# A change to a kernel

A Trainium2 kernel in Tile. Each change is traced through the code before it is run; then its result is given, and at the end why.

## The inputs

From the reference program:

~~~python
D_MODEL = 1024
BATCH = 1
SEQ = 1024
DEPTH = 2
HEAD_DIM = 64
GRID_W = 64
Q_BLOCK = 128
ROPE_THETA = 10000.0
EPS = 1e-6
FORGET_FLOOR = 1e-6
A_HEADS = 6
A_KV_HEADS = 2
B_HEADS = 6
B_QK_DIM = HEAD_DIM // 2
C_HEADS = 4
C_KEY_DIM = 64
C_VAL_DIM = 64
C_CHUNK = 64
A_WIDTH = A_HEADS * HEAD_DIM
B_WIDTH = B_HEADS * HEAD_DIM
C_WIDTH = C_HEADS * C_VAL_DIM
MIX_WIDTH = A_WIDTH + B_WIDTH + C_WIDTH
IN_SIZES = [A_HEADS * HEAD_DIM, A_KV_HEADS * HEAD_DIM, A_KV_HEADS * HEAD_DIM,
            B_HEADS * 2 * B_QK_DIM, B_HEADS * 2 * B_QK_DIM, B_HEADS * HEAD_DIM,
            C_HEADS * C_KEY_DIM, C_HEADS * C_KEY_DIM, C_HEADS * C_KEY_DIM,
            C_HEADS * C_VAL_DIM, C_HEADS * C_VAL_DIM]
IN_TOTAL = sum(IN_SIZES)
D_FF = 4 * D_MODEL
kernel_name = "hymba_style_bidir_hybrid_encoder"
_first_inputs = setup_inputs
_narrow_inputs = setup_inputs
~~~

The reference program's inputs, by name, type and shape:

~~~text
x: float32 [1, 1024, 1024]
c: float32 [1, 1024]
w_mod: float32 [2, 1024, 6144]
b_mod: float32 [2, 6144]
w_in: float32 [2, 1024, 3072]
a_qk_norm: float32 [2, 2, 64]
diff_lambda: float32 [2, 4, 32]
diff_subln: float32 [2, 64]
hgrn_lower_bounds: float32 [2, 256]
hgrn_norm: float32 [2, 64]
w_out: float32 [2, 1024, 1024]
w_ff1: float32 [2, 1024, 4096]
w_ff2: float32 [2, 4096, 1024]
final_norm: float32 [1024]
~~~

## The kernel

This version passes the check below. Parts that the changes do not touch are left out, as marked.

~~~python
import math
from contextlib import ExitStack
import numpy as np
import concourse.bass as bass
import concourse.tile as tile
from concourse import mybir
from concourse._compat import with_exitstack
F32 = mybir.dt.float32
F32R = mybir.dt.float32r
I32 = mybir.dt.int32
AF = mybir.ActivationFunctionType
ALU = mybir.AluOpType
AX = mybir.AxisListType
PSUM = bass.MemoryType.PSUM
DRAM = bass.MemoryType.DRAM
P = 128
D = 1024
S = 1024
KT = D // P
HALF = 512
NFF = 4 * D // P
DEPTH = 2
EPS = 1e-6
FORGET_FLOOR = 1e-6
TINY = 1e-37
CH = 128
NCH = S // CH
LEVELS = (128, 64, 32, 16)
MID = 8
QSCALE = 2.0 ** -24
CSEQ = "fofsffosffsf"
XAT, SAT = 4, 7
NIN = 4
MB = 9
LH = 8
OPRE = 6
DEFER = (False, False)
MODAUX = 0
MACT = ()
OPN = (((0, 3, 6), False, (1, 3, 5)), ((), False, ()))
TAILW = 256
LAG = 99
NEARLY = 2
FINPE = ()
ONPE = ()
LOPOOL = ((), ())
START1 = (True, (0, 2, 4, 6), False)
NIP = ()
ZB = 0
FORD = "xawn"
HP = {"C": 1000, "in": 1000, "post": 1000, "start": 3000, "start1": 1200}
ORDER = """b0 m lm v0 m B00 v1 bk1 m bq1 m bk2 B10 bq2 B20 ak lb m aq0 aq1
aq2 m ff m fb A00 A10 m ci A20 cq0 cg0 cq1 cg1 A21 C A01 A11 B01 B21 B11"""
RAWA = 1
BPOOL = ((1, 1, 1), (1, 1, 1))
MWB = 2
STB = 2
QSTB, KSTB, PB, PTB, T2B, WB, NB, RAWF, WFB = 4, 2, 3, 6, 6, 3, 3, 2, 4
NLEV = len(LEVELS)
SWAP16 = [(i + 16) % 32 for i in range(32)]
T_AQ, T_AK, T_BQ, T_BK, T_CQ, T_CG = 0, 3, 4, 7, 10, 12
G_V0, G_V1, G_FF, G_FB, G_CI = 0, 1, 2, 3, 4
def rope_tables():
    inv = np.float32(10000.0) ** (-np.arange(0, 32, 2, dtype=np.float32) / np.float32(32))
    t = np.arange(S)
    row = (t // 64).astype(np.float32)[:, None] * inv[None, :]
    col = (t % 64).astype(np.float32)[:, None] * inv[None, :]
    one = t.astype(np.float32)[:, None] * inv[None, :]
    out = np.zeros((4, P, S), np.float32)
    for p in range(P):
        sgn = np.float32(-1.0 if (p % 32) < 16 else 1.0)
        a = (row if (p % 64) < 32 else col)[:, p % 16]
        b = one[:, p % 16]
        out[0, p], out[1, p] = np.cos(a), sgn * np.sin(a)
        out[2, p], out[3, p] = np.cos(b), sgn * np.sin(b)
    return out
def halves(L):
    u = np.arange(CH)
    first = u % L < L // 2
    return u[first], u[~first]
def scan_tables():
    r = np.arange(CH)
    kcols, qcols = [], []
    m = np.zeros((2, CH, NLEV + 2, CH), np.float32)
    for i, L in enumerate(LEVELS):
        for u in range(CH):
            bd = (u // L) * L + L // 2
            if u >= bd:
                m[0, (r >= bd) & (r <= u), i, u] = 1
                m[1, (r >= bd) & (r < u), i, u] = 1
            else:
                m[0, (r > u) & (r < bd), i, u] = 1
                m[1, (r >= u) & (r < bd), i, u] = 1
    for u in range(CH):
        bd = (u // MID) * MID + MID // 2
        if u >= bd:
            m[0, (r >= bd) & (r <= u), NLEV, u] = 1
            m[1, (r >= bd) & (r < u), NLEV, u] = -1
        else:
            m[0, (r > u) & (r < bd), NLEV, u] = -1
            m[1, (r >= u) & (r < bd), NLEV, u] = 1
        m[0, r <= u, NLEV + 1, u] = 1
        m[1, r >= u, NLEV + 1, u] = 1
    eye = np.eye(CH, dtype=np.float32)
    scm, sck = [], []
    for d in range(2):
        hv = [halves(L) for L in LEVELS]
        kc = [m[d, :, i, hv[i][d]].T for i in range(NLEV)]
        qc = [m[d, :, i, hv[i][1 - d]].T for i in range(NLEV)]
        scm.append(np.concatenate(kc + [-m[d, :, NLEV]] + qc + [m[d, :, NLEV], m[d, :, NLEV + 1]], 1))
        sck.append(np.concatenate([eye[:, hv[i][d]] for i in range(NLEV)] + [eye], 1))
    tri = np.stack([(r[:, None] > r[None, :]), (r[:, None] < r[None, :])]).astype(np.float32)
    lev = np.zeros((CH, NLEV + 2, CH), np.int32)
    for i, L in enumerate(LEVELS):
        lev[:, i, :] = (r[:, None] // L == r[None, :] // L) & (r[:, None] // (L // 2) != r[None, :] // (L // 2))
    lev[:, NLEV, :] = (r[:, None] // MID == r[None, :] // MID) & (r[:, None] > r[None, :])
    lev[:, NLEV + 1, :] = r[:, None] == r[None, :]
    return np.stack(scm), np.stack(sck), tri, lev
def const_arrays():
    ident = np.eye(P, dtype=np.float32)
    ones = np.ones((P, P), np.float32)
    b = np.arange(P) // 64
    bones = (b[:, None] == b[None, :]).astype(np.float32)
    r = np.arange(8)[:, None, None]
    sel = (r == 4 * (np.arange(P)[None, None, :] // 64) + np.arange(4)[None, :, None]).astype(np.float32)
    m, mk, tri, lev = scan_tables()
    return {
        "cst": np.ascontiguousarray(np.stack([ident, ones, bones])),
        "sel": sel,
        "rope": rope_tables(),
        "scm": m,
        "sct": tri,
        "sck": mk,
        "scl": lev,
    }
@with_exitstack
def tile_hybrid_encoder(ctx: ExitStack, tc: tile.TileContext, I, out, depth=DEPTH, dbg=None):
    nc = tc.nc
    dma = nc.sync.dma_start
    from contextlib import nullcontext
    def hp(k):
        return tc.high_priority(offset=HP[k]) if k in HP else nullcontext()
    nc.scalar.preload_act_table_set("natural_log_exp_and_others")
    dram = ctx.enter_context(tc.tile_pool(name="dram", bufs=1, space=DRAM))
    const = ctx.enter_context(tc.tile_pool(name="const", bufs=1, side="left"))
    psmm = ctx.enter_context(tc.tile_pool(name="psmm", bufs=2, space=PSUM))
    psS = ctx.enter_context(tc.tile_pool(name="psS", bufs=2, space=PSUM))
    psx = ctx.enter_context(tc.tile_pool(name="psx", bufs=2, space=PSUM))
    def mmt():
        return psmm.tile([P, HALF], F32, name="mm", tag="mm")
    def auxt():
        return psx.tile([P, HALF], F32, name="aux", tag="aux")
    def big():
        return psS.tile([P, S], F32, name="S", tag="S")
    cst = const.tile([P, 3, P], F32, name="cst")
    ident, ones, bones = cst[:, 0, :], cst[:, 1, :], cst[:, 2, :]
    sel = const.tile([8, 4, P], F32, name="sel")
    fing = const.tile([P, KT], F32, name="fing")
    modc = [const.tile([P, 48], F32, name=f"modc{l}") for l in range(depth)]
    def load_constants():
        dma(cst, I["cst"].rearrange("i p n -> p i n"))
        dma(modc[0], I["b_mod"][0])
        dma(sel, I["sel"])
        dma(fing, I["fin"])
        for l in range(1, depth):
            dma(modc[l], I["b_mod"][l])
    def sigmoid_parts(pool, z, n, tag, bufs=None):
        a = pool.tile([P, n], F32, name="sg_a", tag=tag, bufs=bufs)
        nc.scalar.activation(a, z, AF.Abs)
        nc.scalar.activation(a, a, AF.Exp, scale=-1.0)
        nc.scalar.activation(a, a, AF.Ln, bias=1.0)
        nc.vector.scalar_tensor_tensor(a, z, 0.0, a, op0=ALU.min, op1=ALU.subtract)
        return a
    cond = const.tile([P, KT], F32, name="cond")
    cin = const.tile([P, KT], F32, name="cin")
    with hp("start"):
        dma(cin, I["cT"])
        ls = sigmoid_parts(const, cin, KT, "ls_c", None)
        nc.scalar.activation(cond, ls, AF.Exp)
        nc.vector.tensor_mul(cond, cond, cin)
    def modulation(l, pool, pieces, on_act):
        for pc_ in pieces:
            acc = pool.tile([P, HALF], F32, name="macc", tag="macc", bufs=1)
            for kt in range(KT):
                w = pool.tile([P, HALF], F32, name="mw", tag="mw", bufs=MWB)
                dma(w, I["w_mod"][l, kt * P:(kt + 1) * P, pc_ * HALF:(pc_ + 1) * HALF])
                c = cond[:, kt:kt + 1]
                if on_act:
                    if kt == 0:
                        nc.scalar.activation(acc, w, AF.Copy, scale=c)
                    else:
                        nc.scalar.activation(w, w, AF.Copy, scale=c)
                        nc.gpsimd.tensor_add(acc, acc, w)
                elif kt == 0:
                    nc.vector.tensor_scalar_mul(acc, w, c)
                else:
                    nc.vector.scalar_tensor_tensor(acc, w, c, acc, op0=ALU.mult, op1=ALU.add)
            mod_pending.append((l, pc_, acc))
            if not DEFER[l]:
                modulation_sums()
    def modulation_sums():
        while mod_pending:
            l, pc_, acc = mod_pending.pop(0)
            with hp("mod"):
                ps = (mmt, auxt)[MODAUX]()
                for j in range(4):
                    nc.tensor.matmul(ps[:, j:j + 1], acc[:, j * P:(j + 1) * P], ones[:, 0:1], start=True, stop=True)
            m = modc[l][:, pc_ * 4:pc_ * 4 + 4]
            nc.vector.tensor_add(m, m, ps[:, 0:4])
            if pc_ // 2 in (1, 4):
                nc.vector.tensor_scalar_add(m, m, 1.0)
    mod_pending = []
    def modulation_start(l, pool, hook):
        cw = pool.tile([P, KT, 15], F32, name="cw", tag="cw", bufs=1)
        nc.gpsimd.memset(cw, 0.0)
        nc.vector.tensor_copy(cw[:, :, 7:8], cond.unsqueeze(2))
        acc = pool.tile([P, D], F32, name="macc0", tag="macc0", bufs=1)
        ps = auxt()
        for kt in range(KT):
            hook(kt)
            w1, w0 = [pool.tile([P, D], F32, name="mw8", tag="mw8", bufs=MB) for _ in range(2)]
            ks = slice(kt * P, (kt + 1) * P)
            dma(w1, I["w_mod"][l, ks, D:2 * D])
            dma(w0, I["w_mod"][l, ks, 0:D])
            if kt == 0:
                nc.vector.tensor_scalar_mul(acc, w1, cond[:, 0:1])
            else:
                nc.vector.scalar_tensor_tensor(acc, w1, cond[:, kt:kt + 1], acc, op0=ALU.mult, op1=ALU.add)
            for j in range(KT):
                nc.tensor.matmul(ps[0:8, 0:P], cw[:, kt, 7 - j:15 - j], w0[:, j * P:(j + 1) * P],
                                 start=kt == 0 and j == 0, stop=kt == KT - 1 and j == KT - 1)
        hook(KT)
        rows = pool.tile([8, P], F32, name="mrow", tag="mrow", bufs=1)
        nc.scalar.copy(rows, ps[0:8, 0:P])
        pt = auxt()
        for j in range(KT):
            nc.tensor.matmul(pt[:, 8 + j:9 + j], acc[:, j * P:(j + 1) * P], ones[:, 0:1], start=True, stop=True)
        nc.tensor.transpose(pt[:, 0:8], rows, ident[0:8, 0:8])
        m = modc[l][:, 0:16]
# ... lines 240 to 242 left out
    def wunit(pool, src):
        if isinstance(pool, list):
            pool.append(pool.pop(0))
            pool = pool[-1]
        raw = pool.tile([P, D], F32, name="w_raw", tag="w_raw", bufs=raw_bufs[0])
        dma(raw, src)
        hi = pool.tile([P, D], F32R, name="w_hi", tag="w_hi")
        nc.scalar.copy(hi, raw)
        lo = pool.tile([P, D], F32R, name="w_lo", tag="w_lo")
        nc.gpsimd.tensor_sub(lo, raw, hi.bitcast(F32))
        return hi, lo
    def mm3(ps, wh, wl, ah, al, first, last):
        nc.tensor.matmul(ps, wh, ah, start=first, stop=False)
        nc.tensor.matmul(ps, wh, al, start=False, stop=False)
        nc.tensor.matmul(ps, wl, ah, start=False, stop=last)
    def split(dst_hi, dst_lo, src, eng=None):
        nc.scalar.copy(dst_hi, src)
        (eng or nc.gpsimd).tensor_sub(dst_lo, src, dst_hi.bitcast(F32))
    def rstd_tile(ps, scale, m, y, t, eng, eps=EPS):
        nc.vector.tensor_scalar(m, ps, -0.5 * scale, -0.5 * eps, op0=ALU.mult, op1=ALU.add)
        nc.scalar.activation(y, m, AF.Ln, scale=-2.0)
        nc.scalar.activation(y, y, AF.Exp, scale=-0.5)
        nc.scalar.activation(t, y, AF.Square)
        eng.tensor_mul(t, t, m)
        nc.vector.scalar_tensor_tensor(y, t, 1.5, y, op0=ALU.add, op1=ALU.mult)
        return y
    def norm_tiles(pool):
        return (pool.tile([P, HALF], F32, name="n_acc", tag="n2"), pool.tile([P, HALF], F32, name="n_y", tag="n_y", bufs=1),
                pool.tile([P, HALF], F32, name="n_t2", tag="n2"))
    def norm_stats(pool, xh, pst, sqtag="n2", on_pe=False, cs=slice(0, HALF), tiles=None, pooladd=()):
        if tiles is None:
            acc = pool.tile([P, HALF], F32, name="n_acc", tag="n2")
# ... lines 275 to 277 left out
        for j in range(KT):
            sq = acc
            if j > 0:
                sq = pool.tile([P, HALF], F32, name="n_sq", tag=sqtag, bufs=2 if sqtag == "ffr" else None)[:, cs]
# ... lines 282 to 284 left out
            elif j > 0:
                (nc.gpsimd if j in pooladd else nc.vector).tensor_add(acc, acc, sq)
        if not on_pe:
            nc.tensor.matmul(ps, ones, acc, start=True, stop=True)
        if tiles is None:
            y = pool.tile([P, HALF], F32, name="n_y", tag="n_y", bufs=1)
            t = pool.tile([P, HALF], F32, name="n_t2", tag="n2")
        return rstd_tile(ps, 1.0 / D, acc, y[:, cs], t[:, cs], nc.vector)
    def norm_out(hpool):
        return [hpool.tile([P, KT, HALF], F32R, name=n, tag="h") for n in ("h_hi", "h_lo")]
    def norm_apply(pool, hpool, xh, y, l, which, inplace, onpool=(), cs=slice(0, HALF), dst=None):
        sh, sc = modc[l][:, 24 * which:24 * which + 8], modc[l][:, 24 * which + 8:24 * which + 16]
        hi, lo = dst or norm_out(hpool)
        for j in range(KT):
            x, h, o = xh[j][:, cs], hi[:, j, cs], lo[:, j, cs]
            t = x if inplace else pool.tile([P, HALF], F32, name="n_t", tag="n2")[:, cs]
# ... lines 301 to 314 left out
    def norm_mod(pool, hpool, xh, l, which, pst, inplace, onpool=(), on_pe=False, pooladd=()):
        return norm_apply(pool, hpool, xh, norm_stats(pool, xh, pst, on_pe=on_pe, pooladd=pooladd), l, which, inplace, onpool)
    def dt_(name, shape):
        return dram.tile(shape, F32, name=name)
# ... lines 319 to 321 left out
    for l in range(depth):
        s = Scr()
        s.x = [[dt_(f"x{l}_{j}_{i}", [P, HALF]) for i in range(2)] for j in range(KT)]
        s.aq = [dt_(f"aq{l}_{j}", [2, P, S]) for j in range(3)]
        s.ak = dt_(f"ak{l}", [2, P, S])
        s.bq = [dt_(f"bq{l}_{j}", [2, P, S]) for j in range(3)]
        s.bk = [dt_(f"bk{l}_{j}", [2, P, S]) for j in range(3)]
# ... lines 329 to 335 left out
    def proj_feat(h, wts):
        ps = mmt()
        hi, lo = h
        for kt in range(KT):
            wh, wl = wts[0][:, kt * P:(kt + 1) * P], wts[1][:, kt * P:(kt + 1) * P]
            mm3(ps, wh, wl, hi[:, kt, :], lo[:, kt, :], kt == 0, kt == KT - 1)
        return ps
# ... lines 343 to 355 left out
    def rope_store(tp, z, sh, cosT, sinT, hs, dst):
        nc.vector.stream_shuffle(sh, z, SWAP16)
        nc.gpsimd.tensor_mul(sh, sh, sinT[:, hs])
        nc.gpsimd.tensor_mul(z, z, cosT[:, hs])
        nc.vector.tensor_add(z, z, sh)
        hi = tp.tile([P, HALF], F32R, name="r_hi", tag="thi", bufs=2)
        lo = tp.tile([P, HALF], F32R, name="r_lo", tag="tlo", bufs=2)
        split(hi, lo, z)
        dma(dst[0, :, hs], hi.bitcast(F32))
        dma(dst[1, :, hs], lo.bitcast(F32))
    def a_post(tp, pt, ps, gcol, cosT, sinT, half, dst):
        hs = slice(half * HALF, (half + 1) * HALF)
        z = tp.tile([P, HALF], F32, name="z", tag="t2")
        nc.scalar.copy(z, ps)
        sq = tp.tile([P, HALF], F32, name="zsq", tag="t2")
# ... lines 371 to 373 left out
        y = tp.tile([P, HALF], F32, name="zy", tag="t2")
        t = tp.tile([P, HALF], F32, name="zt", tag="t2")
# ... lines 376 to 378 left out
    def b_post(tp, zp, ps, scale, cosT, sinT, half, dst):
        hs = slice(half * HALF, (half + 1) * HALF)
        z = zp.tile([P, HALF], F32, name="z", tag="t2")
        nc.scalar.activation(z, ps, AF.Copy, scale=scale)
        t = tp.tile([P, HALF], F32, name="zt", tag="t2")
        rope_store(tp, z, t, cosT, sinT, hs, dst)
    def v_post(tp, ps, tt, heads, s):
        hd = tp.tile([P, 4, 2, 64], F32, name="v_st", tag="st", bufs=STB)
        nc.scalar.copy(hd.rearrange("p h t c -> p t h c"), ps.rearrange("p (t h c) -> p t h c", t=2, h=4))
        for k, h in enumerate(heads):
            dma(s.v[h][:, tt:tt + 2, :], hd[:, k])
    def sm_scores(qs, ks, sl):
        sp = big()
        for hh in range(2):
            for i, q in enumerate(qs):
                nc.tensor.matmul(sp[:, hh * HALF:(hh + 1) * HALF], q[:, sl], ks[:, hh * HALF:(hh + 1) * HALF],
                                 start=i == 0, stop=i == len(qs) - 1)
        return sp
    def sm_exp(ap, sp, nm, z):
        nc.vector.tensor_reduce(nm, sp, axis=AX.X, op=ALU.max, negate=True)
        p = ap["P"].tile([P, S], F32, name="pr", tag="pr")
        nc.scalar.activation(p, sp, AF.Exp, bias=nm, accum_out=z)
        return p
    def token_rows(ap, rr, func, scale, bank):
        nc.tensor.transpose(bank[0:8, 0:P], rr, ident)
        rt = ap["tp"].tile([8, P], F32, name="rt", tag="rt", bufs=1)
        nc.scalar.activation(rt, bank[0:8, 0:P], func, scale=scale)
        return rt
    def transpose_out(p, pt, qb, engines):
        for g in range(2):
            tp = auxt()
            for j in range(4):
                kt = g * 4 + j
                nc.tensor.transpose(tp[:, j * P:(j + 1) * P], p[:, kt * P:(kt + 1) * P], ident)
            engines[g](pt[g][:, :, qb * P:(qb + 1) * P], tp.rearrange("p (j q) -> p j q", j=4))
    def pv(vt, pts, o, hp):
        ps = auxt()
        for kt in range(KT):
            for c in range(2):
                nc.tensor.matmul(ps[64 * c:64 * c + 64, 0:256], vt[:, kt, :], pts[c][kt // 4][:, kt % 4, :],
                                 start=kt == 0, stop=kt == KT - 1)
        nc.scalar.copy(o[64 * hp:64 * hp + 64, 0:256], ps[0:64, 0:256])
        nc.vector.tensor_copy(o[64 * hp:64 * hp + 64, 256:512], ps[64:128, 0:256])
    def load_v(ap, s, h):
        vt = ap["V"].tile([P, KT, 64], F32, name="vt", tag="vt")
        dma(vt, s.v[h])
        return vt
    def o_store(tp, o, cs, l, row, hq):
        n = 256
        hi = tp.tile([P, n], F32R, name="o_hi", tag="ahi", bufs=1)
        lo = tp.tile([P, n], F32R, name="o_lo", tag="alo", bufs=1)
        split(hi, lo, o[:, cs])
        ds = slice(hq * HALF + cs.start, hq * HALF + cs.stop)
        dma(scr[l].o[row][0, :, ds], hi.bitcast(F32))
        dma(scr[l].o[row][1, :, ds], lo.bitcast(F32))
    def pt_tiles(ap):
        return [ap["PT"].tile([P, 4, 256], F32, name="pt", tag="pt", bufs=PTB) for _ in range(2)]
    def attention_a(ap, l, heads, hq):
        s = scr[l]
        hs = slice(hq * HALF, (hq + 1) * HALF)
        for h in heads:
            g = h // 3
            if ap.get("ag") != (g, hq):
                ap["ag"] = (g, hq)
                ks = ap["kst"].tile([P, S], F32R, name="ks", tag="kst")
                for i in range(2):
                    dma(ks.bitcast(F32)[64 * i:64 * i + 64, :], s.ak[i, g * 64:(g + 1) * 64, :])
                ap["ak"], ap["av"] = ks, load_v(ap, s, g)
            ks, vt = ap["ak"], ap["av"]
            if h % 2 == 0:
                ap["o"] = ap["O"].tile([P, HALF], F32, name="o", tag="o")
                ap["rr"] = ap["sm"].tile([P, 8], F32, name="rr", tag="rr", bufs=2)
# ... lines 451 to 453 left out
            for i in range(2):
                q = ap["qst"].tile([P, HALF], F32R, name="qs", tag="qst")
# ... lines 456 to 459 left out
            for qp in range(2):
                pts.append(pt_tiles(ap))
                for qb in range(2):
                    b = 2 * qp + qb
                    c = (h % 2) * 4 + b
                    col = ap["sm"].tile([P, 4], F32, name="col", tag="col")
# ... lines 466 to 480 left out
    def attention_b(ap, l, lamc, subg, heads, hq):
        s = scr[l]
        hs = slice(hq * HALF, (hq + 1) * HALF)
        for h in heads:
            if h % 2 == 0:
                ap["o"] = ap["O"].tile([P, HALF], F32, name="o", tag="o")
                ap["rr"] = ap["sm"].tile([P, 8], F32, name="rr", tag="rr", bufs=2)
# ... lines 488 to 490 left out
            for c in range(2):
                r0 = ((2 * h + c) % 4) * 32
                ks = ap["kst"].tile([P, S], F32R, name="ks", tag="kst")
                qs = ap["qst"].tile([P, HALF], F32R, name="qs", tag="qst")
# ... lines 495 to 501 left out
            for qp in range(2):
                pts.append(pt_tiles(ap))
                for qb in range(2):
# ... lines 505 to 507 left out
                    col = ap["sm"].tile([P, 4], F32, name="col", tag="col")
# ... lines 509 to 525 left out
            if h % 2 == 1:
                tp = ap["tp"]
                rt = token_rows(ap, rr, AF.Square, math.sqrt(64 * EPS), auxt())
                for q in range(2):
                    cs = slice(q * 256, q * 256 + 256)
                    sq, y, t = [tp.tile([P, 256], F32, name="oq", tag="at1", bufs=3) for _ in range(3)]
# ... lines 532 to 540 left out
    def silu_store(tp, ps, half, dst, scale):
        hs = slice(half * HALF, (half + 1) * HALF)
        z = tp.tile([P, HALF], F32, name="z", tag="t2")
        nc.scalar.copy(z, ps)
        a = sigmoid_parts(tp, z, HALF, "t2")
        nc.scalar.activation(a, a, AF.Exp)
        nc.vector.scalar_tensor_tensor(z, z, scale, a, op0=ALU.mult, op1=ALU.mult)
        dma(dst[:, hs], z)
    def gates_store(tp, ps, tt, d, s, lb, lolb):
        n = HALF
        z = tp.tile([P, n], F32, name="z", tag="t2")
        nc.scalar.copy(z, ps)
        a = sigmoid_parts(tp, z, n, "t2")
        def two(t):
            return t.rearrange("p (t c) -> p t c", t=2)
        def bc(t):
            return t.unsqueeze(1).to_broadcast([P, 2, 256])
        nc.vector.tensor_add(two(a), two(a), bc(lolb))
        nc.vector.tensor_sub(z, a, z)
        nc.scalar.activation(a, a, AF.Exp)
        nc.vector.tensor_add(two(a), two(a), bc(lb))
        nc.vector.tensor_scalar_max(a, a, FORGET_FLOOR)
        nc.scalar.activation(a, a, AF.Ln)
        for i, t in enumerate((a, z)):
            st = tp.tile([P, 2, 2, 2, P], F32R, name="g_st", tag="st", bufs=STB)
# ... lines 566 to 570 left out
    def scan_c(cf, cp, l, hgain, fronts_done):
        s = scr[l]
        NC = I["scm"].shape[2]
        NK = I["sck"].shape[2]
        LB = 64 * NLEV
        def rounded(name, src, n):
            t = cf.tile([P, 2, n], F32R, name=name, tag=name, bufs=1)
            for d in range(2):
                ld = cf.tile([P, n], F32, name="c_ld", tag="lf2")
                dma(ld, src[d])
                nc.vector.tensor_copy(t[:, d, :], ld)
            return t
# ... lines 583 to 586 left out
        onr = cf.tile([P, 2], F32R, name="onr", tag="onr", bufs=1)
        nc.vector.tensor_copy(onr, ones[:, 0:2])
        scl = cp.tile([P, NLEV + 2, P], I32, name="scl", tag="scl", bufs=1)
        dma(scl, I["scl"])
        st = cp.tile([P, 2, 2, NCH, P], F32, name="st", tag="st", bufs=1)
        nc.gpsimd.memset(st.rearrange("p a b c e -> p (a b c e)"), 0.0)
        dg = cp.tile([P, 2, 2, P], F32, name="dg", tag="dg", bufs=1)
        nc.gpsimd.memset(dg.rearrange("p a b t -> p (a b t)"), 0.0)
        for i in range(NCH - 1):
            ch = (i, NCH - 1 - i)
            lf = cf.tile([P, 2, 2, 4, P], F32R, name="lf1", tag="lf2")
            vv = cp.tile([P, 2, 2, P], F32, name="vv1", tag="vp2")
# ... lines 599 to 613 left out
            ex = cf.tile([P, 2, 2, P], F32, name="ex1", tag="ex1", bufs=2)
            nc.scalar.activation(ex.rearrange("p a b c -> p (a b c)"), es, AF.Exp)
            lam = cf.tile([P, 8], F32, name="lam1", tag="lam1")
# ... lines 617 to 631 left out
        NT = 2 * CH
        eng = nc.gpsimd
        def front(pr, c0, res):
            tsl = slice(c0 * CH, c0 * CH + NT)
            lf = cf.tile([P, 2, 2, 4, P], F32R, name="lf2", tag="lf2")
            dma(lf.bitcast(F32).rearrange("p c d h n -> p c (d h n)"),
                s.lf[pr][c0:c0 + 2].rearrange("c p d h n -> p c (d h n)"))
            vp = cp.tile([P, 2, 2, P], F32, name="vp2", tag="vp2")
# ... lines 640 to 644 left out
            qt = cf.tile([P, NT], F32, name="q2", tag="q2")
            dma(qt, s.cq[pr][:, tsl])
            gt = cp.tile([P, NT], F32, name="g2", tag="g2")
            dma(gt, s.cg[pr][:, tsl])
            K = cp.tile([P, NLEV, NT], F32, name="K", tag="K")
            Q = cp.tile([P, NLEV, 2, 2, 64], F32, name="Q", tag="Q")
            Km = cp.tile([P, 2, NT], F32, name="Km", tag="Km")
            Qm = cp.tile([P, 2, 2, NT], F32, name="Qm", tag="Qm")
# ... lines 653 to 680 left out
        def scores(res):
            pr, c0, tsl, vp, gt, K, Q, Km, Qm = res
            A = cp.tile([P, 2, 2, P], F32, name="A", tag="A")
            def score(pairs):
                sp = [mmt(), mmt()]
                for i, (k, q) in enumerate(pairs):
                    for c in range(2):
                        for h in range(2):
                            hs = slice(64 * h, 64 * h + 64)
                            o = (2 * i + c) * P
                            nc.tensor.matmul(sp[h][:, o:o + P], k(hs, c), q(hs, c), start=True, stop=True)
                return [t.rearrange("p (i c t) -> p i c t", i=2, c=2) for t in sp]
            def natural(t, i):
                hf = LEVELS[i] // 2
                return lambda hs, c: t[hs, i, :, c, :].rearrange("p x (b l) -> p b x l", l=hf)
            def mid(t):
                return lambda hs, c: t[hs, c * CH:(c + 1) * CH]
            def bc(i):
                return scl[:, i, :].unsqueeze(1).to_broadcast([P, 2, P])
# ... lines 700 to 715 left out
        def output(res):
# ... lines 717 to 724 left out
            o = cp.tile([P, NT], F32, name="o2", tag="o2")
            nc.scalar.activation(o, op[:, 0:NT], AF.Copy, scale=1.0 / QSCALE)
            yield
            sq = cp.tile([P, NT], F32, name="sq2", tag="t1", bufs=4)
# ... lines 729 to 731 left out
            y = cp.tile([P, NT], F32, name="y2", tag="t1", bufs=4)
            t = cp.tile([P, NT], F32, name="t2c", tag="t1", bufs=4)
# ... lines 734 to 736 left out
            hi = cp.tile([P, NT], F32R, name="o_hi", tag="ohi", bufs=1)
            lo = cp.tile([P, NT], F32R, name="o_lo", tag="olo", bufs=1)
# ... lines 739 to 746 left out
            if n < len(units):
                res[n] = []
                run["f"] = front(*units[n], res[n])
            if 0 <= n - 1 < len(units):
                run["s"] = scores(res[n - 1])
            if 0 <= n - 2 < len(units):
                run["o"] = output(res[n - 2])
            for k in CSEQ:
                if k in run:
                    next(run[k], None)
            if n == len(units) - 1:
                fronts_done()
    SIDES = ("left", "right")
    def open_pools(specs):
        c = ExitStack()
        return c, {n: c.enter_context(tc.tile_pool(name=nm, bufs=b, side=sd)) for n, nm, b, sd in specs}
    def load_x(pool, l, half, tag="x"):
        xh = []
        for j in range(KT):
            x = pool.tile([P, HALF], F32, name="x", tag=tag)
            dma(x, I["xT"][j * P:(j + 1) * P, half * HALF:(half + 1) * HALF] if l == 0 else scr[l].x[j][half])
            xh.append(x)
        return xh
    def load_x2(pool):
        xh = []
        for j in range(0, KT, 2):
            x = pool.tile([P, 2, HALF], F32, name="x2", tag="mw8", bufs=MB)
            for i in range(2):
                dma(x[:, i, :], I["xT"][(j + i) * P:(j + i + 1) * P, HALF:])
                xh.append(x[:, i, :])
        return xh
    hctx, h_ = open_pools([("h", "h0", 4, "left")])
    c0, q0 = open_pools([("x", "x_in", KT, "right"), ("n", "n_in", NIN, "right"), ("m", "m_in", 1, "right")])
    xin = []
    def hook(n):
        if n == XAT:
            xin.append(load_x(q0["x"], 0, 0))
            load_constants()
        elif n == SAT:
            y = norm_stats(q0["n"], xin[0], auxt)
            for j in range(KT):
                nc.vector.tensor_mul(xin[0][j], xin[0][j], y)
    with hp("start"):
        modulation_start(0, q0["m"], hook)
        hT = [norm_apply(q0["n"], h_["h"], xin[0], None, 0, 0, True)]
    with hp("start1"):
        xin.append(load_x2(q0["m"]))
        hT.append(norm_mod(q0["n"], h_["h"], xin[1], 0, 0, auxt, *START1))
    c0.close()
    for l in range(depth):
        s = scr[l]
        A, B = SIDES[l % 2], SIDES[1 - l % 2]
        last = l == depth - 1
        lam_init = 0.8 - 0.6 * math.exp(-0.3 * l)
        wctx, w_ = open_pools([("tp", f"t_in{l}", T2B, A), ("w", f"w_in{l}", WB, A)] +
                               ([("z", f"z_in{l}", ZB, A)] if l > 0 and ZB else []))
        actx, ap = open_pools([(n, f"at{l}_{n}", b, B) for n, b in (
            ("tp", 1), ("kst", KSTB), ("qst", QSTB), ("V", 2), ("P", PB), ("PT", 3), ("O", 2), ("sm", 4))])
        wp, tp = w_["w"], w_["tp"]
        raw_bufs[0] = RAWA
        pp = const
        pc = pp.tile([P, 4], F32, name=f"pc{l}")
        dma(pc, I["gains"][l])
        nc.vector.tensor_scalar_mul(pc[:, 0:1], pc[:, 0:1], 0.125)
        nc.vector.tensor_scalar_mul(pc[:, 2:3], pc[:, 2:3], 1.0 - lam_init)
        lam2 = pp.tile([P, 3], F32, name=f"lam2_{l}")
        lb = tp.tile([P, 256], F32, name="lb", tag="lb", bufs=1)
        lolb = tp.tile([P, 256], F32, name="lolb", tag="lolb", bufs=1)
        def lambda_column():
            lp = tp.tile([P, 4, 32], F32, name="lp", tag="t2")
            dma(lp.rearrange("p a b -> p (a b)"), I["lam"][l].partition_broadcast(P))
            pr_ = tp.tile([P, 2, 32], F32, name="pr_", tag="t2")
            for i in range(2):
                nc.vector.tensor_mul(pr_[:, i, :], lp[:, 2 * i, :], lp[:, 2 * i + 1, :])
            nc.vector.reduce_sum(lam2[:, 0:2], pr_, axis=AX.X)
            nc.scalar.activation(lam2[:, 0:2], lam2[:, 0:2], AF.Exp)
            nc.vector.tensor_sub(lam2[:, 2:3], lam2[:, 0:1], lam2[:, 1:2])
            nc.vector.tensor_scalar(lam2[:, 2:3], lam2[:, 2:3], lam_init, -1.0, op0=ALU.add, op1=ALU.mult)
        def lower_bounds():
            lbt = tp.tile([P, DEPTH, 256], F32, name="lbt", tag="t2")
            dma(lbt.rearrange("p a b -> p (a b)"), I["lbs"].partition_broadcast(P))
            nc.vector.tensor_max(lb, lbt[:, 0, :], lbt[:, 1, :])
            for i in range(DEPTH):
                nc.vector.tensor_sub(lbt[:, i, :], lbt[:, i, :], lb)
            nc.scalar.activation(lbt.rearrange("p a b -> p (a b)"), lbt.rearrange("p a b -> p (a b)"), AF.Exp)
            nc.vector.tensor_add(lb, lbt[:, 0, :], lbt[:, 1, :])
            nc.vector.reciprocal(lb, lb)
            for i in range(DEPTH):
                nc.vector.tensor_mul(lbt[:, i, :], lbt[:, i, :], lb)
            if l == 0:
                nc.vector.tensor_sub(lb, lbt[:, 0, :], lbt[:, 0, :])
            else:
                nc.vector.tensor_add(lb, lbt[:, 0, :], lbt[:, 1, :])
                nc.vector.tensor_sub(lb, lb, lbt[:, 0, :])
            nc.vector.tensor_scalar(lb, lb, 0.0, 1.0, op0=ALU.max, op1=ALU.min)
            nc.vector.tensor_scalar(lolb, lb, -1.0, 1.0, op0=ALU.mult, op1=ALU.add)
            nc.vector.tensor_scalar_max(lolb, lolb, TINY)
            nc.scalar.activation(lolb, lolb, AF.Ln)
        def feat_tiles(jobs):
            with hp('in'):
                feat_tiles_(jobs)
        def tok_group(g, post):
            with hp('in'):
                tok_group_(g, post)
        def feat_tiles_(jobs):
            ws = [wunit(wp, I["w_feat"][l, j[0]]) for j in jobs]
            for half in range(2):
                for w, j in zip(ws, jobs):
                    ps = proj_feat(hT[half], w)
                    with hp('post'):
                        j[1](ps, half)
        def tok_group_(g, post):
            units = [wunit(wp, I["w_tok"][l, g, i]) for i in range(2)]
            for tt in range(0, NCH, 2):
                ps = proj_tok(hT, units, tt)
                with hp('post'):
                    post(ps, tt)
        def tables(i):
            c = tp.tile([P, S], F32, name="cosT", tag="tab", bufs=2)
            dma(c, I["rope"][i])
            sn = tp.tile([P, S], F32, name="sinT", tag="tab", bufs=2)
            dma(sn, I["rope"][i + 1])
            return c, sn
        def ci_post(ps, tt):
            z = tp.tile([P, HALF], F32, name="z", tag="t2")
            nc.scalar.copy(z, ps)
            dma(s.cv[tt:tt + 2].rearrange("t p c -> p t c"), z.rearrange("p (t c) -> p t c", t=2))
        jc = lambda t, dst, sc: (t, lambda ps, half: silu_store(tp, ps, half, dst, sc))
        lamc, subg = lam2[:, 2:3], pc[:, 2:3]
        qsc = 32.0 ** -0.5
        mp = [range(4, 12)] if l == 0 else [[]]
        def mod_some(n):
            modulation_sums()
            modulation(0, tp, mp[0][:n], bool(mp[0]) and mp[0][0] in MACT)
            mp[0] = mp[0][n:]
        tab = {}
        def table(i):
            if i not in tab:
                tab[i] = tables(i)
            return tab[i]
        def rope_b(k, dst, sc):
            t = table(2)
            return (k, lambda ps, half: b_post(tp, w_.get("z", tp), ps, sc, t[0], t[1], half, dst))
        def rope_a(k, dst, g):
            t = table(0)
            return (k, lambda ps, half: a_post(tp, ap["PT"], ps, pc[:, g:g + 1], t[0], t[1], half, dst))
        jobs = {
            "v0": lambda: tok_group(G_V0, lambda ps, tt: v_post(tp, ps, tt, (0, 1, 2, 3), s)),
            "v1": lambda: tok_group(G_V1, lambda ps, tt: v_post(tp, ps, tt, (4, 5, 6, 7), s)),
            "ff": lambda: tok_group(G_FF, lambda ps, tt: gates_store(tp, ps, tt, 0, s, lb, lolb)),
            "fb": lambda: tok_group(G_FB, lambda ps, tt: gates_store(tp, ps, tt, 1, s, lb, lolb)),
            "ci": lambda: tok_group(G_CI, ci_post),
            "m": lambda: mod_some(1),
            "lm": lambda_column,
            "lb": lower_bounds,
            "ak": lambda: feat_tiles([rope_a(T_AK, s.ak, 1)]),
            "b0": lambda: feat_tiles([rope_b(T_BK, s.bk[0], 1.0), rope_b(T_BQ, s.bq[0], qsc)]),
            "cq0": lambda: feat_tiles([jc(T_CQ, s.cq[0], 0.125 * QSCALE)]),
            "cq1": lambda: feat_tiles([jc(T_CQ + 1, s.cq[1], 0.125 * QSCALE)]),
            "cg0": lambda: feat_tiles([jc(T_CG, s.cg[0], 1.0)]),
            "cg1": lambda: feat_tiles([jc(T_CG + 1, s.cg[1], 1.0)]),
        }
        for j in range(3):
            jobs[f"bk{j}"] = lambda j=j: feat_tiles([rope_b(T_BK + j, s.bk[j], 1.0)])
            jobs[f"bq{j}"] = lambda j=j: feat_tiles([rope_b(T_BQ + j, s.bq[j], qsc)])
            jobs[f"aq{j}"] = lambda j=j: feat_tiles([rope_a(T_AQ + j, s.aq[j], 0)])
        def attend(tok):
            k, pr, hq = tok[0], int(tok[1]), int(tok[2])
            with hp("att"):
                if k == "A":
                    attention_a(ap, l, (2 * pr, 2 * pr + 1), hq)
                else:
                    ap["ag"] = None
                    attention_b(ap, l, lamc, subg, (2 * pr, 2 * pr + 1), hq)
        def load_o(half, pool, rows, oT=None):
            if oT is None:
                oT = [pool.tile([P, KT, HALF], F32R, name="oT", tag="h") for _ in range(2)]
            for j in rows:
                for i in range(2):
                    dma(oT[i].bitcast(F32)[:, j, :], s.o[j][i, :, half * HALF:(half + 1) * HALF])
            return oT
        for tok in ORDER.split():
            if tok == "C":
                wctx.close()
                hctx.close()
                octx, o_ = open_pools([("h", f"o{l}", 2, A)])
                heads0 = load_o(0, o_["h"], range(OPRE))
                bctx, b_ = open_pools([("c", f"cb{l}", 2, B)])
                cctx, c_ = open_pools([("c", f"ca{l}", 2, A)])
                def early_weights():
                    cctx.close()
                    raw_bufs[0] = 1
                    wctx, w_ = open_pools([("w", f"w0_{l}", WFB // 2, A)])
                    return wctx, w_["w"], [wunit(w_["w"], I["w_out"][l, j]) for j in range(NEARLY)]
                early = []
                with hp("C"):
                    scan_c(c_["c"], b_["c"], l, pc[:, 3:4], lambda: early.append(early_weights()))
                bctx.close()
            elif tok[0] in "AB":
                attend(tok)
            else:
                jobs[tok]()
        fbufs = {"x": KT, "n": NB, "a": 4, "w": WFB // 2}
        wctx, w_first, units0 = early[0]
        fctx, f_ = open_pools([(n, f"ff{l}_{n}", fbufs[n], A) for n in FORD])
        npool, act = f_["n"], f_["a"]
        wp = [f_["w"], w_first]
        g1, g2 = modc[l][:, 16:24], modc[l][:, 40:48]
        G = 2
        NG = NFF // G
        def out_proj(half, xpool, hpool, oT, rows):
            hs = slice(half * HALF, (half + 1) * HALF)
            first = units0 if half == 0 else [wunit(wp, I["w_out"][l, 0])]
            oT = load_o(half, hpool, rows, oT)
            xh = load_x(xpool, l, half)
            for j in range(KT):
                ps = proj_feat(oT, first[j] if j < len(first) else wunit(wp, I["w_out"][l, j]))
                nc.vector.scalar_tensor_tensor(xh[j], ps, g1[:, j:j + 1], xh[j], op0=ALU.mult, op1=ALU.add)
            if dbg is not None and l == 0:
                for j in range(KT):
                    dma(dbg["x1"][j * P:(j + 1) * P, hs], xh[j])
            return xh, norm_mod(npool, hpool, xh, l, 1, (mmt, auxt)[half], False, *OPN[half])
        def w1_units(g):
            return [wunit(wp, I["w_ff1"][l, g * G + i]) for i in range(G)]
        def w2_units(g):
            return [wunit(wp, I["w_ff2"][l, (g * G + i) * P:(g * G + i + 1) * P, :]) for i in range(G)]
        def ff1(h, w1):
            outs = []
            for i in range(G):
                ps = proj_feat(h, w1[i])
                a = act.tile([P, 2, HALF], F32R, name="act", tag="act")
                r = npool.tile([P, HALF], F32, name="ff_r", tag="ffr", bufs=2)
                nc.scalar.activation(r, ps, AF.Relu)
                nc.scalar.activation(a[:, 0, :], r, AF.Square)
                nc.vector.tensor_mul(r, r, r)
                nc.gpsimd.tensor_sub(a[:, 1, :], r, a[:, 0, :].bitcast(F32))
                outs.append(a)
            return outs
        def ff2(xh, w2, acts, wide, c0=0, n=HALF):
            cs = slice(c0, c0 + n)
            for j in range(KT):
                if not wide:
                    ps = mmt()
                elif j % 2 == 0:
                    sp = big()
                    ps = sp[:, 0:n]
                else:
                    ps = sp[:, HALF:HALF + n]
                ws = slice(j * P, (j + 1) * P)
                for i in range(G):
                    mm3(ps, w2[i][0][:, ws], w2[i][1][:, ws], acts[i][:, 0, cs], acts[i][:, 1, cs], i == 0, i == G - 1)
                if not wide:
                    nc.vector.scalar_tensor_tensor(xh[j], ps, g2[:, j:j + 1], xh[j], op0=ALU.mult, op1=ALU.add)
                elif j % 2 == 1:
                    for k in range(2):
                        x = xh[j - 1 + k][:, cs]
                        nc.vector.scalar_tensor_tensor(x, sp[:, k * HALF:k * HALF + n], g2[:, j - 1 + k:j + k], x,
                                                       op0=ALU.mult, op1=ALU.add)
        def ffn_half(xh, h, groups, wide, finish=None):
            groups = list(groups)
            if not groups:
                return
            prev = ff1(h, w1_units(groups[0]))
            for k, g in enumerate(groups):
                nxt = ff1(h, w1_units(groups[k + 1])) if k + 1 < len(groups) else None
                w2 = w2_units(g)
                if finish is None or nxt is not None:
                    ff2(xh, w2, prev, wide)
                else:
                    for c0 in range(0, HALF, TAILW):
                        ff2(xh, w2, prev, wide, c0, TAILW)
                        finish(slice(c0, c0 + TAILW))
                prev = nxt
        def ffn_both(xa, ha, xb, hb, groups, hook):
            prev = None
            end = groups[-1]
            for g in groups:
                w1 = w1_units(g)
                a0 = ff1(ha, w1)
                if prev is not None:
                    ff2(xb, *prev, True)
                w2 = w2_units(g)
                if g == end:
                    ff2(xa, w2, a0, True)
                a1 = ff1(hb, w1)
                if g < end:
                    ff2(xa, w2, a0, True)
                else:
                    tail(0, xa)
                prev = (w2, a1)
                hook(g)
            ff2(xb, *prev, True)
            tiles = norm_tiles(npool)
            if not last:
                nxt.append(norm_out(h_["h"]))
            ffn_half(xb, hb, range(LH), True, lambda cs: tail(1, xb, cs, tiles))
        nxt = []
        def tail(half, xh, cs=slice(0, HALF), tiles=None):
            ts = slice(half * HALF + cs.start, half * HALF + cs.stop)
            if dbg is not None and l == 0:
                for j in range(KT):
                    dma(dbg["x2"][j * P:(j + 1) * P, ts], xh[j][:, cs])
            if not last:
                for j in range(KT):
                    dma(scr[l + 1].x[j][half][:, cs], xh[j][:, cs])
            y = norm_stats(npool, xh, auxt, "ffr", half in (FINPE if last else ONPE), cs, tiles)
            if not last:
                dst = nxt[half] if half < len(nxt) else None
                r = norm_apply(npool, h_["h"], xh, y, l + 1, 0, half not in NIP, LOPOOL[half], cs, dst)
                if dst is None:
                    nxt.append(r)
                return
            for j in range(KT):
                x = xh[j][:, cs]
                if j % 3 == 2:
                    nc.scalar.activation(x, x, AF.Copy, scale=fing[:, j:j + 1])
                    nc.gpsimd.tensor_mul(x, x, y)
                else:
                    nc.vector.scalar_tensor_tensor(x, x, fing[:, j:j + 1], y, op0=ALU.mult, op1=ALU.mult)
                dma(out[j * P:(j + 1) * P, ts], x)
        def hook(g):
            modulation_sums()
            if l + 1 < depth and 0 <= g - LH < 6:
                modulation(l + 1, mpool, (2 * (g - LH), 2 * (g - LH) + 1), False)
        x0, h0 = out_proj(0, f_["x"], o_["h"], heads0, range(OPRE, KT))
        ffn_half(x0, h0, range(LH - 1), False)
        actx.close()
        hctx, h_ = open_pools([("h", f"h{l + 1}", 2 if last else 4, B)])
        xctx, x_ = open_pools([("x", f"xb{l}", KT, B)] + ([] if last else [("m", f"m{l}", 1, B)]))
        mpool = x_.get("m")
        x1, h1 = out_proj(1, x_["x"], h_["h"], None, range(KT))
        ffn_half(x0, h0, range(LH - 1, LH), True)
        ffn_both(x0, h0, x1, h1, range(LH, NG), hook)
        hT = nxt
        xctx.close()
        fctx.close()
        wctx.close()
        octx.close()
    hctx.close()
def lay_out(inputs):
    a = {k: np.asarray(v) for k, v in inputs.items()}
    def feat(w):
        k, n = w.shape
        return w.reshape(k // P, P, n // P, P).transpose(2, 1, 0, 3).reshape(n // P, P, k)
    def tok(w):
        return w.reshape(2, 4, P, 256).transpose(0, 2, 1, 3).reshape(2, P, 1024)
    o = {}
    o["xT"] = a["x"][0].T
    o["cT"] = a["c"].reshape(KT, P).T
    o["w_mod"] = a["w_mod"]
    o["b_mod"] = a["b_mod"].reshape(DEPTH, 48, P).transpose(0, 2, 1)
    wf, wt = [], []
    for l in range(DEPTH):
        w = a["w_in"][l]
        fc = [w[:, 0:512], w[:, 640:1408], w[:, 1792:2048], w[:, 2816:3072]]
        wf.append(feat(np.concatenate(fc, 1)))
        v = np.concatenate([w[:, 512:640], w[:, 1408:1792]], 1)
        wt.append(np.stack([tok(v[:, 0:256]), tok(v[:, 256:512]), tok(w[:, 2048:2304]), tok(w[:, 2304:2560]),
                            tok(w[:, 2560:2816])]))
    o["w_feat"], o["w_tok"] = np.stack(wf), np.stack(wt)
    o["w_out"] = np.stack([feat(a["w_out"][l]) for l in range(DEPTH)])
    o["w_ff1"] = np.stack([feat(a["w_ff1"][l]) for l in range(DEPTH)])
    o["w_ff2"] = a["w_ff2"]
    qk = a["a_qk_norm"]
    o["gains"] = np.stack([np.stack([np.tile(qk[l, 0], 2), np.tile(qk[l, 1], 2), np.tile(a["diff_subln"][l], 2),
                                     np.tile(a["hgrn_norm"][l], 2)], 1) for l in range(DEPTH)])
    o["lam"] = a["diff_lambda"].reshape(DEPTH, 128)
    o["lbs"] = a["hgrn_lower_bounds"].reshape(DEPTH * 256)
    o["fin"] = a["final_norm"].reshape(KT, P).T
    o.update(const_arrays())
    return {k: np.ascontiguousarray(v) for k, v in o.items()}
def kernel(**inputs):
    import concourse.bacc as bacc
    from concourse.bass_utils import run_bass_kernel_spmd
    nc = bacc.Bacc("TRN2", target_bir_lowering=False, num_devices=1)
    data = lay_out(inputs)
    aps = {}
    for name, arr in data.items():
        aps[name] = nc.dram_tensor(f"in_{name}", arr.shape, mybir.dt.from_np(arr.dtype), kind="ExternalInput").ap()
    out = nc.dram_tensor("out_0_dram", (D, S), F32, kind="ExternalOutput").ap()
    with tile.TileContext(nc, schedule_with_timeline_sim=True) as tc:
        tile_hybrid_encoder(tc, aps, out)
    r = run_bass_kernel_spmd(nc, [{f"in_{k}": v for k, v in data.items()}], core_ids=[0])
    got = r.results[0]["out_0_dram"]
    return np.ascontiguousarray(np.asarray(got).T)[None]
~~~

## The check

Each version is built for the chip and then run in the instruction-level simulator with its race detector on. The run must end, and the outputs must be finite and agree with the reference within bounds. A version can fail by a data race, a semaphore race, a deadlock, NaN or inf, wrong values, a read of memory that it has not written, or a refusal by the build. The simulator fills memory that was never written with NaN and refuses most reads of bytes that still belong to an earlier tile. Tile gives a tile its slot at its first write; tiles of one tag take their slots in the order in which the code first writes them, while other ready work may be reordered; a deadlock over slots is found when the kernel is built.

## Change 1, to the kernel above

~~~diff
--- before.py
+++ after.py
@@ -49,8 +49,8 @@
 ZB = 0
 FORD = "xawn"
 HP = {"C": 1000, "in": 1000, "post": 1000, "start": 3000, "start1": 1200}
-ORDER = """b0 m lm v0 m B00 v1 bk1 m bq1 m bk2 B10 bq2 B20 ak lb m aq0 aq1
-aq2 m ff m fb A00 A10 m ci A20 cq0 cg0 cq1 cg1 A21 C A01 A11 B01 B21 B11"""
+ORDER = """b0 m lm v0 m B00 v1 bk1 m bq1 m bk2 B10 bq2 B20 lb m ff m fb m ci ak aq0 aq1
+aq2 m cq0 cg0 cq1 cg1 C A00 A10 A20 A01 A11 A21 B01 B21 B11"""
 RAWA = 1
 BPOOL = ((1, 1, 1), (1, 1, 1))
 MWB = 2
~~~

### Trace

1. The diff has one hunk, the `ORDER` string.
   - First line: `ak` and `aq0 aq1 aq2` move after `ci`. `lb m ff m fb m ci` now follows `B20`.
   - Second line: `A00 A10 A20 A21` move from before `C` to after it. The tail is now `C A00 A10 A20 A01 A11 A21 B01 B21 B11`.
   - Touched, among others: the order of first writes in tags `t2`, `kst`, `qst`, `vt`, `pt` and `o`, the DRAM scratch `s.ak`, `s.aq`, `s.o`, and the `m` pieces. No tile shape or pool size changes.

2. Is any modulation piece lost? `mp = [range(4, 12)]` holds 8 pieces, and each `m` takes one. The old order has `m` after b0, v0, bk1, bq1, lb, aq2, ff and A10, which is 8. The new one has it after b0, v0, bk1, bq1, lb, ff, fb and aq2, again 8. All come before `C`, so `tp` is still open and `modc[0]` is complete. For l = 1 the list is empty in both orders.

3. Are the RoPE tables still valid? `table(2)` takes both `tab` slots (bufs=2) at `b0`. `table(0)` then replaces them at `ak`. Uses of table 2 are b0, bk1, bq1, bk2 and bq2, all ahead of `ak`; uses of table 0 are ak and aq0 to aq2, all from `ak` onward. No closure reaches back to a replaced table.

4. Do the gates have their bounds? `gates_store` reads `lb` and `lolb`. `lower_bounds` writes both at token `lb`, which precedes `ff` and `fb`. The C inputs ff, fb, ci, cq0, cg0, cq1, cg1, v0 and v1 are all still produced before `C`. Closed.

5. Does attention A survive the closing of `wctx` and `hctx` at `C`?
   - The printed lines use `ap[...]`, opened in `actx`, which closes only after the first `ffn_half`. They also use `psS` and `psx`, which stay open throughout. Part of `attention_a` is left out.
   - Cached keys: A00 (heads 0, 1) sets ag (0,0). A10 has head 2 on g=0 and head 3 on g=1, giving (1,0). A20 (heads 4, 5) reuses (1,0).
   - A01 reloads for (0,1); A11 moves to (1,1) at head 3; A21 reuses (1,1). No B token falls between. `s.ak` and `s.aq` are written before `C`. Nothing here breaks.

6. What does token `C` itself read? After the closes it runs `heads0 = load_o(0, o_["h"], range(OPRE))` with `OPRE = 6`.
   - The loop is `for j in rows: for i in range(2): dma(oT[i].bitcast(F32)[:, j, :], s.o[j][i, :, half * HALF:(half + 1) * HALF])`.
   - For half 0 this is 12 DMAs: j = 0 to 5, i = 0 and 1, columns 0 to 511 of each `s.o[j]`.

7. Who writes those columns? `o_store` writes `scr[l].o[row][0, :, ds]` and `[1, :, ds]`, with `ds` starting at `hq * HALF + cs.start`. For hq = 0, `cs` 0..256 and 256..512 cover columns 0 to 511.
   - The calls and their row arguments inside `attention_a` are left out. The widths still bound them: A has 6 heads of 64 (3 rows of 128), B 3 rows, C 2 rows, 8 in all.
   - In the passing order, exactly six pair tokens with hq = 0 precede `C`: B00 B10 B20 A00 A10 A20, three rows from each of A and B. They match the six rows loaded at `C`. The other two rows come from `load_o` inside `out_proj` with `range(OPRE, KT)`, after the scan.

8. In the new order, only B00, B10 and B20 precede `C` with hq = 0. The three rows of A have no writer in columns 0 to 511 when the load is issued. Could the dependency tracker reorder this? It follows the order of the code: the load comes first, and the later `o_store` to the same bytes is a write after a read, so it must wait for the load. The load cannot be made to wait for a later write.

9. Is the stale data refreshed later? `out_proj(0, f_["x"], o_["h"], heads0, range(OPRE, KT))` passes `heads0` as `oT`, and `load_o` then fills rows 6 and 7 only. Rows 0 to 5 stay as loaded at `C`, and `proj_feat(oT, ...)` multiplies all eight. So the half-0 output projection takes three unwritten rows.

10. Is l = 0 certain to meet never-written bytes? The scratch tiles are per layer, as with the `dt_(f"x{l}_...")` names, though the `s.o` line is left out. No earlier pass over layer 0 exists, so those DRAM bytes have had no writer. The simulator's fill is NaN.

11. Half 1 is sound: `out_proj(1, ...)` loads `range(KT)` after all tokens, including A01, A11 and A21. The old A21 slot before `C` carried no data needed inside `scan_c`.

12. Weighing: the fault is on every schedule. Token `C` reads half 0 of the A rows of `s.o` before A00, A10 and A20 write them. The first thing met is the read of unwritten scratch; NaN further on would be its consequence. No race is expected, because read and later write are ordered, in the wrong direction. The forecast is a read of never-written memory, with NaN as the next most likely label.

Verdict before the run: it reads memory that it has not written, or goes out of bounds (chance of passing: 3 in 100).

### Result

The version produced NaN or inf.

~~~text
NonfiniteError: o0_0_126 has 65536 nan elements, 100%
~~~

## Trying a fix

Steps 6 to 9 hold. In `o0_0_126`, `o0_0` likely names layer 0, row 0 of `s.o`; 65536 is 128 × 512, one plane's half-0 load. The repair must place that load after A00, A10 and A20; `OPRE = 0` moves it into `out_proj` without assuming the row order.

~~~diff
--- before.py
+++ after.py
@@ -34,5 +34,5 @@
 MB = 9
 LH = 8
-OPRE = 6
+OPRE = 0
 DEFER = (False, False)
 MODAUX = 0
~~~

At `C`, `range(0)` issues no load; `out_proj` then fills all eight rows of `heads0`, after every attention token and the scan. The two `oT` tiles get their slots at that later first write, still ahead of `norm_out` in the two slots of tag `h`, while the pool stays open. No space is added. What remains is the untried schedule: a slot deadlock or a fault in left-out lines of `attention_a`. Both look unlikely. Chance of passing: 89 in 100.

The patched version passed the check.

The run confirms that loading all eight rows in `out_proj`, after every token, passes; the patched version was not run on a chip. The patch cures the fault and keeps the new `ORDER`. It gives up the preload at `C`, also for the B rows written by then. Another place to mend is the row list of that `load_o`, but which rows are B's rests on left-out lines. The reading of `o0_0` was marked as likely.

## Why change 1 failed

The deciding rule is that dependencies follow the order of the code: a load traced before a store is not made to wait for it. It comes from how Tile tracks accesses to a tile, here the DRAM scratch `s.o`.

In the passing kernel the same load stood after all six half-0 tokens, so each loaded row already had its writer.

A chip would be harmed too: the projection would multiply whatever bytes the scratch held (not run).

The trace in hindsight. The verdict's label, a read of memory not written, was not the one reported. Steps 6 to 9 decided it and hold.

Step 12, "The forecast is a read of never-written memory, with NaN as the next most likely label", ranked the two labels wrongly. The check reported NaN, in what is likely the scratch tensor itself and not further on.

Step 4, "The C inputs ff, fb, ci, cq0, cg0, cq1, cg1, v0 and v1", is false for the last two. `v_post` writes `s.v`, which `load_v` reads for attention; `ci` writes `s.cv`, likely the scan's values.

The report supports step 10 on the unseen `s.o` line. Steps 5, 7 and 10 rested partly on left-out lines. The patched version passed, so the run showed no second fault.

To carry over. When a change moves producers past a load of their results, list the rows and columns that the load reads and find each one's writer earlier in the new order of the code. Also check whether a later load refreshes the prefetched rows.
